# A change to a kernel

A Trainium2 kernel in raw Bass. Each change is traced through the code before it is run; then its result is given, and at the end why.

## The inputs

From the reference program:

~~~python
D_MODEL = 1024
BATCH = 1
SEQ = 512
DEPTH = 1
N_META = 16
EPS = 1e-6
POOL_WINDOWS = (2, 4, 8, 16)
N_POOL_GROUPS = 4
D_POOL = D_MODEL // 2
POOL_GROUP = D_POOL // N_POOL_GROUPS
N_HEADS = 8
D_LAT = D_MODEL // 8
N_IDX_HEADS = 8
D_IDX = 32
INDEX_SCALE = (N_IDX_HEADS ** -0.5) * (D_IDX ** -0.5)
ATTN_SCALE = D_LAT ** -0.5
Q_BLOCK = 128
TOP_K_MAX = 256
D_CONV = D_MODEL // 2
CONV_WIDTH = 3
N_BRANCH = 3
D_FF = -(-8 * D_MODEL // (3 * 256)) * 256
SPLITS = (D_POOL, N_HEADS * D_LAT, D_LAT, N_IDX_HEADS * D_IDX, D_IDX,
          N_IDX_HEADS, D_CONV, D_CONV, D_CONV, N_BRANCH * D_MODEL)
N_IN = sum(SPLITS)
PLE_DIM = 256
HEAD_DIM = 64
FOX_HEADS = 8
SB_HEADS = 8
FOX_WIDTH = FOX_HEADS * HEAD_DIM
SB_WIDTH = SB_HEADS * HEAD_DIM
D_FF_2 = 2816
FORGET_BIAS_INIT = 2.0
IN_SIZES = (FOX_WIDTH, FOX_WIDTH, FOX_WIDTH, FOX_HEADS, SB_WIDTH, SB_WIDTH, SB_WIDTH, D_MODEL, D_MODEL)
IN_WIDTH = 3 * FOX_WIDTH + FOX_HEADS + 3 * SB_WIDTH + 2 * D_MODEL
def setup_inputs(seed=0):
    out = dict(first_inputs(seed))
    for name, value in second_inputs(seed + 1).items():
        if name != "x":
            out[name + "_2"] = value
    return out
def setup_inputs(seed=0):
    import zlib
    import numpy as np
    out = dict(_drawn_inputs(seed))
    spreads = {}
    factors = {'b_gate': 8.0,
     'kv_norm_g': 3.856,
     'ffn1_norm_2': 2.801,
     'forget_bias_2': 45.992,
     'q_norm_2': 8.0,
     'k_norm_2': 8.0,
     'ffn2_norm_2': 3.363,
     'ple_norm_2': 54.576}
    for name, (base, spread) in spreads.items():
        noise = np.random.default_rng([zlib.crc32(name.encode()), seed]).standard_normal(out[name].shape)
        drawn = base * np.exp(spread * noise) if base else spread * noise
        out[name] = __import__('jax').numpy.asarray(drawn.astype(out[name].dtype))
    for name, factor in factors.items():
        out[name] = (out[name] * factor).astype(out[name].dtype)
    return out
~~~

## The kernel

This version passes the check below. Parts that the changes do not touch are left out, as marked.

~~~python
from contextlib import ExitStack
import concourse.bass as bass
from concourse import mybir
F32 = mybir.dt.float32
F32R = mybir.dt.float32r
ACT = mybir.ActivationFunctionType
ALU = mybir.AluOpType
AX = mybir.AxisListType
P = 128
D = 1024
DK = D // P
T = 512
META = 16
TM = T + META
HALF = TM // 2
QB = T // P
# ... lines 17 to 19 left out
HEADS = 8
D_LAT = 128
ATTN_SCALE = D_LAT ** -0.5
D_IDX = 32
# ... lines 24 to 27 left out
HEAD_DIM = 64
DOWN_K = (8, 8, 6)
NEG = -1.0e30
SEL_LO = 32
UNITS = 4
# ... lines 33 to 35 left out
KW = D_IDX + HEADS
S_FQ, S_FK, S_FV, S_FL, S_SQ, S_SK, S_SV, S_GF, S_GS = 0, 512, 1024, 1536, 1544, 2056, 2568, 3080, 4104
C_LAT, C_QI, C_Q, C_U, C_CC, C_CU, C_CB, C_AC, C_B, C_O = 0, 1, 2, 6, 8, 10, 12, 14, 26, 34
# ... lines 39 to 41 left out
C_PG, C_PP, N_CHUNKS = 169, 173, 174
V_N1, V_N2, V_FIN, V_F1, V_MX, V_F2, V_PL, V_BG, V_PS, V_CW, V_KV, V_QN, V_KN, V_ROWS, V_FP = (
    0, 8, 16, 24, 32, 40, 48, 56, 80, 84, 96, 97, 98, 99, 99)
SB_STEPS, _n = [], 0
for _third in range(48):
# ... lines 47 to 52 stand in the diff
    return t[:, n, :] if isinstance(n, int) else t[:, bass.ds(n, 1), :].rearrange("p o t -> p (o t)")
def col(t, n):
    return t[:, n:n + 1] if isinstance(n, int) else t[:, bass.ds(n, 1)]
def build(nc, I, out):
    with ExitStack() as ctx:
        def sb(name, shape, dt=F32):
            return ctx.enter_context(nc.sbuf_tensor(name, shape, dt))
        def sem(name):
            return ctx.enter_context(nc.semaphore(name))
        hT = sb("hT", [P, DK, TM])
        xh = sb("xh", [P, DK, TM], F32R)
        xl = sb("xl", [P, DK, TM], F32R)
# ... lines 65 to 68 left out
        rt = sb("rt", [P, TM])
        sq = sb("sq", [P, TM])
        ssum = sb("ssum", [P, TM])
        vec = sb("vec", [P, V_ROWS + DK])
        ident = sb("ident", [P, P])
        identr = sb("identr", [P, P], F32R)
        ones = sb("ones", [P, P])
# ... lines 76 to 80 left out
        eps = sb("eps", [P, 1])
        wi = sb("wi", [P, QB, HEADS])
# ... lines 83 to 91 left out
        def at(name, off, shape, dt=F32):
            n = 1
            for s in shape[1:]:
                n *= s
            assert off + n <= arena_cols, name
            return nc.alloc_sbuf_tensor_at(name, shape, dt, offset=start + 4 * off)
# ... lines 98 to 104 left out
        cT = at("cT", 0, [P, TM])
        ctok = at("ctok", 528, [P, QB + 1, P])
        qT = at("qT", 1168, [P, HEADS, T])
        ath = at("ath", 1168, [P, HEADS, T], F32R)
        sc = at("sc", 5264, [P, QB, TM])
        ah = at("ah", 7376, [P, 4, T], F32R)
        al = at("al", 9424, [P, 4, T], F32R)
        coh = at("coh", 11472, [P, 4, T], F32R)
# ... lines 113 to 119 stand in the diff
        u = at("u", 19760, [P, 4, TM])
        pooled = at("pooled", 15568, [P, 4, T])
        win = at("win", 17616, [P, 2, TM])
        cc = at("cc", 18672, [P, 4, TM])
# ... lines 124 to 165 left out
        ps = ctx.enter_context(nc.psum_tensor("ps", [P, 8, 512], F32))
        raw_in = [sem("raw_in0"), sem("raw_in1")]
        raw_taken = sem("raw_taken")
        w_hi = sem("w_hi")
        w_lo = sem("w_lo")
        tile_done = sem("tile_done")
        acc_free = sem("acc_free")
        consts, ones_done = sem("consts"), sem("ones_done")
        x_in, vec_in, misc_in = sem("x_in"), sem("vec_in"), sem("misc_in")
        x_turned, x_copied, vec_turned, vec_done = sem("x_turned"), sem("x_copied"), sem("vec_turned"), sem("vec_done")
        sq_done, ssum_done, xh_done, x_split = sem("sq_done"), sem("ssum_done"), sem("xh_done"), sem("x_split")
# ... lines 177 to 183 stand in the diff
        pooled_done, mix_done, ah_done, a_split = sem("pooled_done"), sem("mix_done"), sem("ah_done"), sem("a_split")
        co_done, coh_done, co_split = sem("co_done"), sem("coh_done"), sem("co_split")
        sig_done, mul_done, m_done, mh_done, m_split = (
            sem("sig_done"), sem("mul_done"), sem("m_done"), sem("mh_done"), sem("m_split"))
        silu_done, h_done, h_hi, h_split = sem("silu_done"), sem("h_done"), sem("h_hi"), sem("h_split")
        xn_done, gain_done = sem("xn_done"), sem("gain_done")
        sq2_done, ssum2_done, ms2_done, rt2_done = sem("sq2_done"), sem("ssum2_done"), sem("ms2_done"), sem("rt2_done")
        att = {k: {n: sem(f"{k}_{n}") for n in (
            "lg_ready", "mx_done", "lg_read", "exp_done", "p_ready", "pt_ready", "pt_copy_a", "pt_copy_d", "pv_ready", "hi_done",
            "y_split")} for k in ("dsa", "fox", "sb")}
        hq_done, hq_ss, hq_rt, hq_out = sem("hq_done"), sem("hq_ss"), sem("hq_rt"), sem("hq_out")
        rtok_turned, rtok_done = sem("rtok_turned"), sem("rtok_done")
        fz_done, ft_done, f_done, f_hi, f_lo, sel_done = (
            sem("fz_done"), sem("ft_done"), sem("f_done"), sem("f_hi"), sem("f_lo"), sem("sel_done"))
        z_capped, sp_done = sem("z_capped"), sem("sp_done")
        p_in, p_turned, p_copied, ph_done, p_split = (
            sem("p_in"), sem("p_turned"), sem("p_copied"), sem("ph_done"), sem("p_split"))
        o_done, o_turned, o_copied, o_out = sem("o_done"), sem("o_turned"), sem("o_copied"), sem("o_out")
        def bank(c, t):
            return 4 * (c % 2) + 2 * t
        def n_cols(c):
            if c == C_LAT:
                return DK * (P + KW)
            if c == C_FL:
                return DK * HEADS
            for d in C_D:
                if d <= c < d + 12 and (c - d) % 3 == 2:
                    return DOWN_K[2] * CW
# ... lines 212 to 217 stand in the diff
        block = ctx.enter_context(nc.Block())
        @block.sync
        def _(sp):
            def slot(c, k, w):
# ... lines 222 to 228 left out
            def square(c, w, at_col, per=0, i=None):
                s = slot(c, DK, CW)
                sel = slice(at_col, at_col + CW) if isinstance(at_col, int) else bass.ds(sp.snap(at_col), CW)
# ... lines 232 to 236 left out
            def ffn(f, gate, up, down):
                with sp.Fori(0, FK // 2) as i:
# ... lines 239 to 243 left out
                with sp.Fori(0, 2) as i:
                    for j in range(2):
                        sel = bass.ds(sp.snap(i * (2 * CW) + j * CW), CW)
                        for r, kn in enumerate(DOWN_K):
                            c = C_D[f] + 3 * j + r
                            s = slot(c, kn, CW)
                            k0, hk = sum(DOWN_K[:r]), kn // 2
# ... lines 251 to 314 left out
        def _(pool):
            pool.memset(ident[:], 0.0).then_inc(consts, 1)
# ... lines 317 to 321 left out
            pool.affine_select(out=ident[:], in_=ident[:], compare_op=ALU.not_equal, fill=1.0, base=0, **tri).then_inc(consts, 1)
# ... lines 323 to 327 left out
            def low(c, per=0, i=None):
                n = n_cols(c)
                pool.wait_ge(w_hi, lin(c + 1, per, i))
                pool.tensor_tensor(wlo[:, c % 2, 0:n], raw[:, c % 2, 0:n], whi[:, c % 2, 0:n].bitcast(F32),
                                   ALU.subtract).then_inc(w_lo, 1)
            def run(c0, c1, body):
                with pool.Fori(0, (c1 - c0) // body) as i:
                    for j in range(body):
                        low(c0 + j, body, i)
# ... lines 337 to 358 left out
        def _(pe):
# ... lines 360 to 366 left out
            def chunk(c, hi, lo, per=0, i=None, X=None, full=(False, False), widths=(P, P), between=None, steps=None, ready=None):
                s, w = c % 2, sum(widths)
                pe.wait_ge(w_lo, lin(c + 1, per, i))
                for t in range(2):
                    if c >= 2:
                        pe.wait_ge(acc_free, lin(2 * (c - 2) + t + 1, 2 * per, i))
                    b, m, o0 = bank(c, t), widths[t], sum(widths[:t])
                    for k in range(DK):
                        if X is not None:
                            x_ready(X, k, t)
                        if ready is not None and t == 0:
                            pe.wait_ge(m_split, ready + k + 1)
                        w_of = lambda wt: wt[:, s, w * k + o0:w * k + o0 + m]
                        if full[t]:
                            for z in range(2):
                                cs = slice(HALF * z, HALF * z + HALF)
                                mm = passes(ps[0:m, b + z, 0:HALF], s, w_of, hi[:, k, cs], lo[:, k, cs], k == 0, k == DK - 1)
                        else:
                            cs = slice(0, T) if hi.shape[2] == T else slice(META, TM)
# ... lines 386 to 393 stand in the diff
            def norm_sums(S, c):
                pe.wait_ge(ssum_done, 9 * (S + 1))
                if S == 0:
                    for z in range(2):
                        mm = pe.matmul(ps[:, 5 + 2 * z, 0:HALF], ones[:], ssum[:, HALF * z:HALF * z + HALF], start=True, stop=True)
                else:
                    mm = pe.matmul(ps[:, bank(c + 1, 0) + 1, :], ones[:], ssum[:, META:TM], start=True, stop=True)
                if S == 2:
                    pe.wait_ge(ssum2_done, 9)
                    mm = pe.matmul(ps[:, bank(c + 1, 1) + 1, :], ones[:], ssum2, start=True, stop=True)
                mm.then_inc(ss_done, 1)
            def pair(c, hi_a, lo_a, hi_b, lo_b, per, i):
                s = c % 2
                pe.wait_ge(w_lo, lin(c + 1, per, i))
                for t in range(2):
                    pe.wait_ge(acc_free, lin(2 * (c - 2) + t + 1, 2 * per, i))
                    for z, (h, l) in enumerate(((hi_a, lo_a), (hi_b, lo_b))):
                        for k in range(4):
                            o = CW * (4 * z + k) + P * t
                            mm = passes(ps[:, bank(c, t) + z, :], s, lambda wt: wt[:, s, o:o + P],
                                        h[:, k, :], l[:, k, :], k == 0, k == 3)
                    mm.then_inc(tile_done, 1)
            def ffn(f, S, X):
# ... lines 417 to 423 left out
                with pe.Fori(0, 2) as i:
                    for j in range(2):
                        for r, kn in enumerate(DOWN_K):
                            cr, k0 = c + 3 * j + r, sum(DOWN_K[:r])
                            pe.wait_ge(w_lo, lin(cr + 1, 6, i))
                            if j == 0:
                                pe.wait_ge(h_split, FK * f + k0 + kn)
                            for t in range(2):
                                if r == 0:
                                    pe.wait_ge(acc_free, lin(2 * (c - 2 + j) + t + 1, 4 * j + 2 * t + 6, i))
                                for k in range(kn):
                                    o = CW * k + P * t
                                    mm = passes(ps[:, bank(c + j, t), :], cr % 2, lambda wt: wt[:, cr % 2, o:o + P],
                                                fh[:, k0 + k, :], fl[:, k0 + k, :], r == 0 and k == 0, r == 2 and k == kn - 1)
                                mm.then_inc(tile_done, 1)
            pe.wait_ge(consts, 9)
            pe.wait_ge(vec_in, 16 * 15)
            pe.transpose(ps[:, 7, 0:V_ROWS], vt[:], ident[0:V_ROWS, 0:V_ROWS]).then_inc(vec_turned, 1)
            pe.wait_ge(x_in, 32)
            for n in range(DK):
# ... lines 444 to 446 left out
                for q in range(QB):
                    pe.transpose(ps[:, b, P * q:P * q + P], xt[:, q, P * n:P * n + P], ident[:])
                if n == 3:
                    pe.wait_ge(vec_done, 1)
                pe.transpose(ps[:, b + 1, 0:META], mt[:, P * n:P * n + P], ident[0:META, 0:META]).then_inc(x_turned, 1)
# ... lines 452 to 491 stand in the diff
            pe.wait_ge(acc_free, 2 * C_CB)
            for g in range(4):
                pe.wait_ge(pooled_done, g + 1)
                pe.matmul(ps[:, 2 * g + 1, :], pwt[:, g, :], pooled[:, g, :], start=True, stop=True).then_inc(mix_done, 1)
            chunk(C_CB + 1, xh, xl)
            with pe.Fori(0, 2) as i:
                for q in range(2):
                    c = C_AC + 3 * q
                    chunk(c, xh, xl, 6, i)
                    chunk(c + 1, xh, xl, 6, i)
# ... lines 502 to 505 left out
            def attention(A, read, scores, key_tiles, value_piece, bank_left, extra=0):
# ... lines 507 to 510 left out
                def step(n):
                    if n + 2 < QB * HEADS:
                        qk(n + 2)
                    h, q = divmod(n, QB)
                    if n < QB * HEADS:
                        pe.wait_ge(A["p_ready"], n + 1)
                        if n >= 1:
                            pe.wait_ge(A["pt_copy_a"], n)
                            if extra:
                                pe.wait_ge(A["pt_copy_d"], n)
                        key_tiles(n, q).then_inc(A["pt_ready"], 1)
                    if h >= 1:
                        if q == 0:
                            pe.wait_ge(A["pt_copy_a"], n)
                            if extra:
                                pe.wait_ge(A["pt_copy_d"], n)
                            bank_left(h - 1)
                        mm = value_piece(h - 1, q)
                        if q == QB - 1:
                            mm.then_inc(A["pv_ready"], 1)
                return qk, step
            A = att["dsa"]
            pe.wait_ge(acc_free, 2 * C_B)
            def dsa_scores(n):
# ... lines 535 to 537 left out
                mm = pe.matmul(ps[:, b, 0:min(w, 512)], qT[:, h, P * q:P * q + P], cT[:, 0:min(w, 512)], start=True, stop=True)
                if w > 512:
                    mm = pe.matmul(ps[:, b + 1, 0:w - 512], qT[:, h, P * q:P * q + P], cT[:, 512:w], start=True, stop=True)
# ... lines 541 to 546 left out
            def dsa_piece(h, q):
# ... lines 548 to 550 left out
                for j in ((0,), (1,), (2, 3))[q - 1]:
                    mm = pe.matmul(o[:, P * j:T], ctok[:, j, :], p[:, j, P * j:T], start=False, stop=j == QB - 1)
# ... lines 553 to 556 left out
            qk, step = attention(A, "mx_done", dsa_scores, dsa_turn, dsa_piece, dsa_split, extra=1)
# ... lines 558 to 577 left out
            pe.wait_ge(rs_done, 4)
            for q in range(QB):
                mm = pe.transpose(ps[:, 1, P * q:P * q + P], rs[:, META + P * q:META + P * q + P], ident[:])
            mm.then_inc(rtok_turned, 1)
            head_sums(0)
            head_sums(1)
            for n, c in ((2, C_FK), (4, C_FK + 1)):
                chunk(c, xh, xl)
                head_sums(n)
                head_sums(n + 1)
            def tokens(c, steps=None):
                s = c % 2
                pe.wait_ge(w_lo, c + 1)
                for t in range(2):
                    pe.wait_ge(acc_free, 2 * (c - 2) + t + 1)
                    for z in range(2):
                        q = 2 * t + z
                        o = ps[:, bank(c, t), CW * z:CW * z + CW]
                        for k in range(DK):
                            th, tl = (x[:, k, META + P * q:META + P * q + P] for x in (xh, xl))
                            ch, clo = (wt[:, s, CW * k:CW * k + CW] for wt in (whi, wlo))
                            pe.matmul(o, th, ch, start=k == 0, stop=False)
                            pe.matmul(o, th, clo, start=False, stop=False)
                            mm = pe.matmul(o, tl, ch, start=False, stop=k == DK - 1)
# ... lines 602 to 608 stand in the diff
                mm = passes(ps[0:HEADS, bank(C_FL, 0), :], 0, lambda wt: wt[:, C_FL % 2, HEADS * k:HEADS * k + HEADS],
                            xh[:, k, META:TM], xl[:, k, META:TM], k == 0, k == DK - 1)
            mm.then_inc(tile_done, 2)
            head_sums(6)
            head_sums(7)
            tokens(C_FV)
            tokens(C_FV + 1)
            F = att["fox"]
            def row(h):
                return HEAD_DIM * (h % 2)
            def fox_scores(n):
                h, q = divmod(n, QB)
# ... lines 621 to 626 left out
            def turn(n, q):
                for j in range(q + 1):
                    mm = pe.transpose(ps[:, 5, P * j:P * j + P], pu[:, n % UNITS, P * j:P * j + P], ident[:])
                return mm
# ... lines 631 to 641 left out
            qk, step = attention(F, "exp_done", fox_scores, turn, value_piece(vF), pair_split(F))
            pe.wait_ge(hq_out, 8)
            pe.wait_ge(f_lo, 1)
            pe.wait_ge(sel_done, 1)
            pe.wait_ge(rtok_done, 1)
            qk(0)
# ... lines 648 to 654 stand in the diff
                    tokens(c, steps=run)
            B = att["sb"]
            def sb_scores(n):
                h, q = divmod(n, QB)
# ... lines 659 to 663 left out
            qk, step = attention(B, "lg_read", sb_scores, turn, value_piece(vS), pair_split(B))
            pe.wait_ge(acc_free, 2 * C_SV)
            pe.wait_ge(F["exp_done"], QB * HEADS)
            qk(0)
            qk(1)
# ... lines 669 to 677 stand in the diff
                for q in range(2):
                    pair(C_MX + q, yfh, yfl, ysh, ysl, 2, i)
            with pe.Fori(0, 2) as i:
                for j in range(2):
                    chunk(C_O2 + j, m2h, m2l, 2, i, ready=DK)
            ffn(2, 4, 4)
            chunk(C_PG, xh, xl, X=5, between=lambda: norm_sums(5, C_PG))
            chunk(C_PG + 1, xh, xl)
            pe.wait_ge(p_in, 16)
            pe.wait_ge(rs_done, 6)
            for j in range(2):
                for q in range(QB):
                    mm = pe.transpose(ps[:, 1 + 2 * j, P * q:P * q + P], pt[:, q, P * j:P * j + P], ident[:])
                mm.then_inc(p_turned, 1)
            chunk(C_PG + 2, xh, xl)
            chunk(C_PG + 3, xh, xl)
# ... lines 694 to 696 left out
            def turn_back(n):
# ... lines 698 to 700 left out
                for q in range(QB):
                    mm = pe.transpose(ps[:, 2 * (n % 4), P * q:P * q + P], hT[:, n, META + P * q:META + P * q + P], ident[:])
                mm.then_inc(o_turned, 1)
            for n in range(DK):
                if n >= 4:
                    pe.wait_ge(acc_free, 2 * C_PP + n - 3)
                for k in range(2):
                    o = D * k + P * n
                    mm = passes(ps[:, 2 * (n % 4) + 1, :], 0, lambda wt: wt[:, C_PP % 2, o:o + P],
                                pTh[:, k, :], pTl[:, k, :], k == 0, k == 1)
                mm.then_inc(tile_done, 1)
# ... lines 712 to 716 left out
        def _(act):
# ... lines 718 to 727 left out
            def high(c, per=0, i=None):
                n = n_cols(c)
                act.wait_ge(raw_in[c % 2], raw_level(c, per, i))
                if c >= 2:
                    act.wait_ge(tile_done, lin(2 * (c - 1), 2 * per, i))
                act.activation(whi[:, c % 2, 0:n], raw[:, c % 2, 0:n], ACT.Copy).then_inc(w_hi, 1)
            def gained(n, gain, per=0, i=None, lo=META):
                nn = lin(n, per, i)
                act.activation(one(xh, nn)[:, lo:TM], one(hT, nn)[:, lo:TM], ACT.Copy,
                               scale=col(vec, lin(gain + n, per, i))).then_inc(xh_done, 1)
# ... lines 738 to 740 left out
            def square(n, per=0, i=None, lo=META):
                act.activation(sq[:, lo:TM], one(hT, lin(n, per, i))[:, lo:TM], ACT.Square).then_inc(sq_done, 1)
            def feed(S, n, gain, per=0, i=None):
# ... lines 744 to 748 left out
                if S == 2:
                    act.activation(sq2, one(hT, lin(n, per, i))[:, META:TM], ACT.Square,
                                   scale=col(vec, lin(V_FIN + n, per, i))).then_inc(sq2_done, 1)
            def root(S):
                act.wait_ge(ss_done, S + 1)
                if S == 0:
                    act.activation(rt[:, 0:HALF], ps[:, 5, 0:HALF], ACT.Sqrt, bias=eps[:], scale=1.0 / D)
                    act.activation(rt[:, HALF:TM], ps[:, 7, 0:HALF], ACT.Sqrt, bias=eps[:], scale=1.0 / D).then_inc(rt_done, 1)
                else:
                    c = {1: C_F[0], 2: C_F[1], 3: C_FQ, 4: C_F[2], 5: C_PG}[S]
                    act.activation(rt[:, META:TM], ps[:, bank(c + 1, 0) + 1, :], ACT.Sqrt,
                                   bias=eps[:], scale=1.0 / D).then_inc(rt_done, 1)
            def ffn(f, S, gain):
                c = C_F[f]
                def up(c, n, per=0, i=None):
# ... lines 764 to 767 left out
                    act.activation(one(fh, lin(n, per, i)), tmp[:, 3, :], ACT.Copy).then_inc(h_hi, 1)
                root(S)
                if f == 1:
                    act.wait_ge(ms2_done, 1)
                    act.activation(rt[:, META:TM], ssum2, ACT.Sqrt, bias=eps[:], scale=1.0 / D).then_inc(rt2_done, 1)
# ... lines 773 to 785 left out
            def project(c, S, gain):
                with act.Fori(0, 2) as i:
                    for j in range(2):
# ... lines 789 to 792 left out
                        high(c + j + 2, 2, i)
            act.wait_ge(vec_turned, 1)
            act.activation(vec[:, 0:V_ROWS], ps[:, 7, 0:V_ROWS], ACT.Copy).then_inc(vec_done, 1)
            act.wait_ge(vec_done, 1)
            for n in range(DK):
                act.wait_ge(x_turned, n + 1)
                act.activation(hT[:, n, META:TM], ps[:, 2 * (n % 4), :], ACT.Copy).then_inc(x_copied, 1)
                act.activation(hT[:, n, 0:META], ps[:, 2 * (n % 4) + 1, 0:META], ACT.Copy).then_inc(x_copied, 1)
                act.wait_ge(x_copied, 2 * n + 2)
                gained(n, V_N1, lo=0)
                if n == 0:
                    high(0)
            high(1)
            for n in range(DK):
                added(0, n)
                square(n, lo=0)
            act.wait_ge(ones_done, 1)
# ... lines 810 to 839 stand in the diff
                act.wait_ge(co_done, g + 1)
                act.activation(coh[:, g, :], co[:], ACT.Copy).then_inc(coh_done, 1)
            for g in range(4):
                act.wait_ge(mix_done, g + 1)
                act.activation(ah[:, g, :], ps[:, 2 * g + 1, :], ACT.Copy, scale=col(vec, V_PS + g)).then_inc(ah_done, 1)
            high(C_CB + 3)
            for g in range(2, 4):
                act.wait_ge(co_done, g + 1)
                act.activation(coh[:, g, :], co[:], ACT.Copy).then_inc(coh_done, 1)
            def gate(c, kind, q, bias, per, i):
                for t in range(2):
                    act.wait_ge(acc_free, lin(2 * c + t + 1, 2 * per, i))
                    g = tmp[:, 2 * kind + t, :]
                    b = {} if bias is None else {"bias": col(vec, lin(bias + 2 * q + t, 4, i))}
                    act.activation(g, g, ACT.Sigmoid, **b).then_inc(sig_done, 1)
            with act.Fori(0, 2) as i:
                for q in range(2):
                    c = C_AC + 3 * q
                    high(c + 2, 6, i)
                    gate(c, 0, q, V_BG, 6, i)
                    high(c + 3, 6, i)
# ... lines 861 to 866 left out
            def copy_turned(A, n, bank_no, turned):
# ... lines 868 to 871 left out
                act.activation(turned[h % 2][:, 0:q + 1, P * q:P * q + P],
                               ps[:, bank_no, 0:P * (q + 1)].rearrange("p (j t) -> p j t", j=q + 1),
                               ACT.Copy).then_inc(A["pt_copy_a"], 1)
            A = att["dsa"]
# ... lines 876 to 883 left out
            for n in range(QB * HEADS + QB):
# ... lines 885 to 888 left out
                if n % QB == QB - 1 and n >= QB:
                    h = n // QB - 1
                    act.wait_ge(A["pv_ready"], h + 1)
                    act.activation(ath[:, h, :], ps[:, 6 + h % 2, :], ACT.Copy).then_inc(A["hi_done"], 1)
            def merged(hi, n, t, buf, m0, per, i):
                act.wait_ge(m_done, lin(m0 + n, per, i))
                act.activation(one(hi, lin(n - 1, per, i)), buf, ACT.Copy).then_inc(mh_done, 1)
            with act.Fori(0, 4) as i:
                for t in range(2):
                    act.wait_ge(acc_free, lin(2 * C_B + t + 1, 4, i))
                    act.activation(tmpb[:, t, :], tmpb[:, t, :], ACT.Sigmoid,
                                   bias=col(vec, lin(V_BG + DK + t, 2, i))).then_inc(sig_done, 1)
# ... lines 901 to 909 left out
            def head_root(n):
                act.wait_ge(hq_ss, n + 1)
                act.activation(rtq[:, n % 4, :], ps[:, 5 + 2 * (n % 2), :], ACT.Sqrt, bias=eps[:],
                               scale=1.0 / HEAD_DIM).then_inc(hq_rt, 1)
# ... lines 914 to 941 left out
            F = att["fox"]
# ... lines 943 to 965 left out
            B = att["sb"]
# ... lines 967 to 1023 left out
        def _(dve):
            steps = [0]
            def link(ins):
                ins.then_inc(dve_seq, 1)
                steps[0] += 1
                dve.wait_ge(dve_seq, steps[0])
            def stt(o, a, s, b, op0, op1):
                return dve.scalar_tensor_tensor(o, a, s, b, op0, op1)
# ... lines 1032 to 1051 left out
            def root(S):
                lo = 0 if S == 0 else META
                dve.wait_ge(rt_done, S + 1)
                dve.reciprocal(rs[:, lo:TM], rt[:, lo:TM]).then_inc(rs_done, 1)
                dve.wait_ge(rs_done, S + 1)
            def closing_root():
# ... lines 1058 to 1061 left out
                dve.tensor_tensor(ssum2, ssum2, ps[:, bank(C_F[1] + 1, 1) + 1, :], ALU.mult).then_inc(ms2_done, 1)
                for n in range(DK):
                    x = hT[:, n, META:TM]
                    stt(x, x, vec[:, V_FIN + n:V_FIN + n + 1], r, ALU.mult, ALU.mult).then_inc(xn_done, 1)
# ... lines 1066 to 1068 left out
                dve.tensor_tensor(rsx, rsx, r, ALU.mult).then_inc(rs_done, 1)
                dve.wait_ge(rs_done, 3)
            rsx = rs[:, META:TM]
            rs2 = rs[:].rearrange("p (z t) -> p z t", z=2)
            def done(c, t, per=0, i=None):
                dve.wait_ge(tile_done, lin(2 * c + t + 1, 2 * per, i))
            def scaled(o, c, t, per=0, i=None):
                done(c, t, per, i)
                dve.tensor_tensor(o, ps[0:o.shape[0], bank(c, t), :], rsx[0:o.shape[0]], ALU.mult).then_inc(acc_free, 1)
            def scaled_full(o, c, t):
                done(c, t)
                m, b = o.shape[0], bank(c, t)
                dve.tensor_tensor(o.rearrange("p (z t) -> p z t", z=2), ps[0:m, b:b + 2, 0:HALF], rs2[0:m],
                                  ALU.mult).then_inc(acc_free, 1)
            def update(n, b, factor, inc, per=0, i=None):
                x = one(hT, lin(n, per, i))[:, META:TM]
                stt(x, ps[:, b, :], factor, x, ALU.mult, ALU.add).then_inc(acc_free, inc)
            def ffn(f, S, factor, gain):
# ... lines 1087 to 1091 left out
                with dve.Fori(0, FK // 2) as i:
                    for j in range(2):
# ... lines 1094 to 1098 left out
                        dve.tensor_tensor(tmp[:, 3, :], tmp[:, 1, :], tmp[:, 2, :], ALU.mult).then_inc(h_done, 1)
                        dve.wait_ge(h_hi, lin(n + 1, 2, i))
                        nn = lin(j, 2, i)
                        dve.tensor_tensor(one(fl, nn), tmp[:, 3, :], one(fh, nn).bitcast(F32), ALU.subtract).then_inc(h_split, 1)
# ... lines 1103 to 1115 left out
            def project(c, S, gain):
                clear(S)
                with dve.Fori(0, 2) as i:
                    for j in range(2):
                        for t in range(2):
                            n = 2 * j + t
                            done(c + j, t, 2, i)
                            update(n, bank(c + j, t), 1.0, 1, 4, i)
                            dve.wait_ge(acc_free, lin(2 * (c + j) + t + 1, 4, i))
                            feed(S, n, gain, 4, i)
            dve.memset(eps[:], EPS)
            dve.memset(ones[:], 1.0).then_inc(ones_done, 1)
            clear(0)
            dve.wait_ge(consts, 9)
            dve.tensor_copy(identr[:], ident[:])
            dve.tensor_scalar(causalr[:], causal[:], -1.0, None, ALU.mult)
            dve.tensor_copy(strictr[:], strict[:])
            dve.wait_ge(vec_done, 1)
            dve.tensor_tensor(vec[:, V_FP:V_FP + DK], vec[:, V_FIN:V_FIN + DK], vec[:, V_F1:V_F1 + DK], ALU.mult).then_inc(gain_done, 1)
            dve.wait_ge(gain_done, 1)
            for n in range(DK):
                split(0, n, V_N1, lo=0)
            for n in range(DK):
                add_square(0, n, lo=0)
# ... lines 1140 to 1171 stand in the diff
                    for _ in range(TOP_K // 8):
                        link(dve.max(m8[:], s))
                        link(dve.match_replace(s, m8[:], s, TAKEN))
                        yield
                    link(dve.tensor_scalar(s, s, TAKEN, NEG, ALU.not_equal, ALU.mult))
                    link(dve.tensor_tensor(diag, diag, causal[:], ALU.add))
                    yield
            steps_of_search = search()
# ... lines 1180 to 1188 stand in the diff
                    dve.wait_ge(pooled_done, g)
                for d in range(g + 1):
                    sh, lo = 1 << d, (2 << d) - 1
                    nxt = win[:, d % 2, :]
                    link(dve.tensor_tensor(nxt[:, lo:TM], cur[:, lo:TM], cur[:, lo - sh:TM - sh], ALU.add))
                    cur = nxt
                stt(pooled[:, g, :], cur[:, META:TM], 1.0 / (2 << g), u[:, g, META:TM], ALU.mult, ALU.subtract).then_inc(pooled_done, 1)
            for j in range(2):
                for t in range(2):
                    scaled_full(u[:, 2 * j + t, :], C_U + j, t)
                some_search(5)
                dve.wait_ge(acc_free, 2 * (C_U + j) + 2)
# ... lines 1201 to 1203 left out
            for j in range(2):
                for t in range(2):
                    scaled_full(cc[:, 2 * j + t, :], C_CC + j, t)
                some_search(7)
            for j in range(2):
                for t in range(2):
# ... lines 1210 to 1213 left out
                    link(dve.tensor_scalar(cy[:, g, :], cv[:, META - 2:TM - 2], vec[:, V_CW + g:V_CW + g + 1], None, ALU.mult))
                    for r in (1, 2):
                        w = V_CW + 4 * r + g
                        link(stt(cy[:, g, :], cv[:, META - 2 + r:TM - 2 + r], vec[:, w:w + 1], cy[:, g, :], ALU.mult, ALU.add))
                some_search(5)
            def gated_conv(c):
                for t in range(2):
                    g = 2 * (c - C_CB) + t
# ... lines 1222 to 1225 left out
                    dve.tensor_tensor(co[:], co[:], cy[:, g, :], ALU.mult).then_inc(co_done, 1)
                    dve.wait_ge(coh_done, g + 1)
                    dve.wait_ge(co_done, g + 1)
                    dve.tensor_tensor(col_[:, g, :], co[:], coh[:, g, :].bitcast(F32), ALU.subtract).then_inc(co_split, 1)
            gated_conv(C_CB)
            for g in range(4):
                dve.wait_ge(ah_done, g + 1)
                stt(al[:, g, :], ps[:, 2 * g + 1, :], vec[:, V_PS + g:V_PS + g + 1], ah[:, g, :].bitcast(F32),
                    ALU.mult, ALU.subtract).then_inc(a_split, 1)
# ... lines 1235 to 1247 stand in the diff
                        dve.wait_ge(sig_done, lin(4 * q + 2 + t + 1, 8, i))
                        dve.tensor_tensor(tmp[:, t, :], tmp[:, t, :], ps[:, b, :], ALU.mult).then_inc(mul_done, 1)
                        dve.tensor_tensor(tmp[:, 2 + t, :], tmp[:, 2 + t, :], ps[:, b + 1, :], ALU.mult).then_inc(acc_free, 1)
                        dve.wait_ge(mul_done, lin(2 * q + t + 1, 4, i))
# ... lines 1252 to 1257 stand in the diff
                dve.tensor_scalar(probs, probs, rden[:, n:n + 1], None, ALU.mult).then_inc(A["p_ready"], 1)
            A = att["dsa"]
            def dsa_unit(n):
                w, b = META + P * (n % QB + 1), 2 * (n % 2)
# ... lines 1262 to 1265 left out
                dve.tensor_tensor_reduce(lm[:, n % 2, 0:w], logits, sc[:, n % QB, 0:w], -1.0, 3.0e38, ALU.add, ALU.min,
                                         nmx[:, n:n + 1]).then_inc(A["mx_done"], 1)
            def dsa_meta(n):
                h, q = divmod(n, QB)
# ... lines 1270 to 1276 left out
            for n in range(QB * HEADS + QB):
# ... lines 1278 to 1283 left out
                if n % QB == QB - 1 and n >= QB:
                    h = n // QB - 1
                    dve.wait_ge(A["hi_done"], h + 1)
                    dve.tensor_tensor(atl[:, h, :], ps[:, 6 + h % 2, :], ath[:, h, :].bitcast(F32),
                                      ALU.subtract).then_inc(A["y_split"], 1)
            def merged(lo_part, hi_part, buf, n, m0, per, i):
                nn = lin(n, per, i)
                dve.wait_ge(mh_done, lin(m0 + n + 1, per, i))
                dve.tensor_tensor(one(lo_part, nn), buf, one(hi_part, nn).bitcast(F32), ALU.subtract).then_inc(m_split, 1)
            with dve.Fori(0, 4) as i:
                for t in range(2):
                    scaled(tmpb[:, t, :], C_B, t, 2, i)
                for t in range(2):
# ... lines 1297 to 1299 left out
                    dve.tensor_tensor(g, g, ps[:, bank(C_B + 1, t), :], ALU.mult).then_inc(acc_free, 1)
                    dve.wait_ge(acc_free, lin(2 * (C_B + 1) + t + 1, 4, i))
                    dve.tensor_tensor(g, g, one(msum, lin(t, 2, i)), ALU.add).then_inc(m_done, 1)
# ... lines 1303 to 1312 left out
            def head_normed(n):
# ... lines 1314 to 1319 left out
                stt(dst[:, n % 4, :], qs[:, n % 4, :], vec[:, g:g + 1], r, ALU.mult, ALU.mult).then_inc(hq_out, 1)
# ... lines 1321 to 1343 left out
            dve.tensor_tensor(fz[:], ps[0:HEADS, bank(C_FL, 0), :], rsx[0:HEADS], ALU.mult).then_inc(acc_free, 2)
# ... lines 1345 to 1357 left out
            F = att["fox"]
# ... lines 1359 to 1389 left out
            B = att["sb"]
# ... lines 1391 to 1465 left out
~~~

## The check

Each version is built for the chip and then run in the instruction-level simulator with its race detector on. The run must end, and the outputs must be finite and agree with the reference within bounds. A version can fail by a data race, a semaphore race, a deadlock, NaN or inf, wrong values, a read of memory that it has not written, or a refusal by the build. The simulator fills memory that was never written with NaN and refuses most reads of bytes that still belong to an earlier tile.

## Change 1, to the kernel above

~~~diff
--- before.py
+++ after.py
@@ -47,6 +47,9 @@
     _k = 1 if _third < 18 or _third % 3 != 1 and _third < 42 or _third in (44, 47) else 0
     SB_STEPS.append(range(_n, _n + _k))
     _n += _k
+SCORES = [(q, h, k0, min(k0 + w, META + P * (q + 1)))
+          for q in range(QB) for w in [META + P * (q + 1) if q < QB - 1 else HALF]
+          for h in range(HEADS) for k0 in range(0, META + P * (q + 1), w)]
 def lin(value, per=0, i=None):
     return value if i is None else i * per + value
 def one(t, n):
@@ -113,7 +116,9 @@
         col_ = at("col_", 13520, [P, 4, T], F32R)
         cl = at("cl", 15568, [P, TM])
         kw = at("kw", 16096, [KW, TM])
-        kiT = at("kiT", 16624, [P, TM])
+        qst = at("qst", 7376, [3 * D_IDX, HEADS, T], F32R)
+        kst = at("kst", 11472, [3 * D_IDX, TM], F32R)
+        qih = at("qih", 12000, [P, 2, T], F32R)
         qiT = at("qiT", 17152, [P, 2, T])
         rl = at("rl", 18176, [P, 2, TM])
         rc = at("rc", 19232, [P, TM])
@@ -177,7 +182,8 @@
         ss_done, rt_done, rs_done = sem("ss_done"), sem("rt_done"), sem("rs_done")
         dve_seq = sem("dve_seq")
         act_seq = sem("act_seq")
-        ki_rep, wi_turned, wi_done = sem("ki_rep"), sem("wi_turned"), sem("wi_done")
+        ks_hi, ks_lo, qi_hi, qst_hi, qst_lo, wi_turned, wi_done = (
+            sem("ks_hi"), sem("ks_lo"), sem("qi_hi"), sem("qst_hi"), sem("qst_lo"), sem("wi_turned"), sem("wi_done"))
         s_ready, relu_done, score_acc = sem("s_ready"), sem("relu_done"), sem("score_acc")
         csq_done, css_done, crt_done, c_done, c_turned, ctok_done = (
             sem("csq_done"), sem("css_done"), sem("crt_done"), sem("c_done"), sem("c_turned"), sem("ctok_done"))
@@ -212,6 +218,8 @@
             return CH
         def raw_level(c, per, i):
             return lin(32 * (c // 2 + 1), 16 * per, i)
+        def score_bank(n):
+            return 2 * (n % 4) + 1
         kin = "(k p) n -> p k n"
         w1 = I["w_in"][0].rearrange(kin, p=P)
         w2 = I["w_in_2"][0].rearrange(kin, p=P)
@@ -386,8 +394,8 @@
                             mm = passes(ps[0:m, b, :], s, w_of, hi[:, k, cs], lo[:, k, cs], k == 0, k == DK - 1)
                         if k == DK - 1:
                             mm.then_inc(tile_done, 1)
-                        if steps and k in THIRDS:
-                            steps(3 * t + THIRDS.index(k))
+                        if steps:
+                            steps(t, k)
                     if t == 0 and between:
                         between()
             THIRDS = (2, 5, DK - 1)
@@ -452,40 +460,45 @@
             pe.wait_ge(x_copied, 12)
             chunk(C_LAT, xh, xl, X=0, full=(True, True), widths=(P, KW))
             chunk(C_QI, xh, xl, between=lambda: norm_sums(0, C_QI))
-            chunk(C_Q, xh, xl)
-            pe.wait_ge(acc_free, 2)
-            for q in range(QB):
-                mm = pe.transpose(ps[:, 1, HEADS * q:HEADS * q + HEADS], kw[D_IDX:KW, META + P * q:META + P * q + P],
-                                  ident[D_IDX:KW, D_IDX:KW])
-            mm.then_inc(wi_turned, 1)
-            pe.wait_ge(ki_rep, 64)
-            pe.wait_ge(acc_free, 2 * C_QI + 2)
-            pe.wait_ge(wi_done, 1)
-            for n in range(QB * HEADS):
-                q, h = divmod(n, HEADS)
-                wq = (META + P * (q + 1)) // 2
-                g = D_IDX * (h % 4)
-                if n >= 2:
-                    pe.wait_ge(relu_done, n - 1)
+            def latent_sums():
+                pe.wait_ge(csq_done, 1)
                 for z in range(2):
-                    mm = pe.matmul(ps[:, 4 + 2 * (n % 2) + z, 0:wq], qiT[g:g + D_IDX, h // 4, P * q:P * q + P],
-                                   kiT[g:g + D_IDX, wq * z:wq * z + wq], start=True, stop=True)
-                mm.then_inc(s_ready, 1)
-            pe.wait_ge(csq_done, 1)
-            pe.wait_ge(acc_free, 2 * C_Q + 1)
-            for z in range(2):
-                mm = pe.matmul(ps[:, z, 0:HALF], ones[:], sq[:, HALF * z:HALF * z + HALF], start=True, stop=True)
-            mm.then_inc(css_done, 1)
-            pe.wait_ge(relu_done, QB * HEADS)
-            chunk(C_Q + 1, xh, xl)
-            pe.wait_ge(c_done, 1)
-            for q in range(QB):
-                pe.transpose(ps[:, 5, P * q:P * q + P], cT[:, META + P * q:META + P * q + P], ident[:])
-            pe.transpose(ps[0:META, 7, 0:P], cT[:, 0:META], ident[:]).then_inc(c_turned, 1)
-            chunk(C_Q + 2, xh, xl)
-            chunk(C_Q + 3, xh, xl)
+                    mm = pe.matmul(ps[:, 5 + 2 * z, 0:HALF], ones[:], sq[:, HALF * z:HALF * z + HALF], start=True, stop=True)
+                mm.then_inc(css_done, 1)
+                for q in range(QB):
+                    mm = pe.transpose(ps[:, 1, HEADS * q:HEADS * q + HEADS], kw[D_IDX:KW, META + P * q:META + P * q + P],
+                                      ident[D_IDX:KW, D_IDX:KW])
+                mm.then_inc(wi_turned, 1)
+            chunk(C_Q, xh, xl, between=latent_sums)
+            def score(n):
+                q, h, k0, k1 = SCORES[n]
+                if n >= 4:
+                    pe.wait_ge(relu_done, n - 3)
+                pe.matmul(ps[:, score_bank(n), 0:k1 - k0], qst[:, h, P * q:P * q + P], kst[:, k0:k1],
+                          start=True, stop=True).then_inc(s_ready, 1)
+            for j in range(3):
+                def run(t, k):
+                    n = DK * (2 * j + t - 1) + k
+                    if n == 0:
+                        pe.wait_ge(qst_hi, 8)
+                        pe.wait_ge(qst_lo, 4)
+                        pe.wait_ge(ks_hi, 2)
+                        pe.wait_ge(ks_lo, 1)
+                        pe.wait_ge(wi_done, 1)
+                        pe.wait_ge(crt_done, 1)
+                    if 0 <= n < len(SCORES):
+                        score(n)
+                chunk(C_Q + 1 + j, xh, xl, steps=run)
+            def turn_latents():
+                pe.wait_ge(relu_done, len(SCORES))
+                pe.wait_ge(c_done, 1)
+                for q in range(QB):
+                    pe.transpose(ps[:, 5, P * q:P * q + P], cT[:, META + P * q:META + P * q + P], ident[:])
+                pe.transpose(ps[0:META, 7, 0:P], cT[:, 0:META], ident[:]).then_inc(c_turned, 1)
+            pe.wait_ge(relu_done, len(SCORES) - 2)
+            chunk(C_U, xh, xl, full=(True, True), between=turn_latents)
             pe.wait_ge(ctok_done, 2)
-            for c in range(C_U, C_CB):
+            for c in range(C_U + 1, C_CB):
                 chunk(c, xh, xl, full=(True, True))
             chunk(C_CB, xh, xl)
             pe.wait_ge(misc_in, 32)
@@ -602,7 +615,7 @@
                             if z and k == DK - 1:
                                 mm.then_inc(tile_done, 1)
                             if steps and (z, k) in ((0, 4), (1, 2), (1, DK - 1)):
-                                steps(3 * t + ((0, 4), (1, 2), (1, DK - 1)).index((z, k)))
+                                steps(t, THIRDS[((0, 4), (1, 2), (1, DK - 1)).index((z, k))])
             pe.wait_ge(w_lo, C_FL + 1)
             pe.wait_ge(acc_free, 2 * (C_FL - 2) + 1)
             for k in range(DK):
@@ -648,7 +661,9 @@
             qk(1)
             for j in range(6):
                 c = C_SQ + j
-                run = lambda third: step(6 * j + third)
+                def run(t, k):
+                    if k in THIRDS:
+                        step(6 * j + 3 * t + THIRDS.index(k))
                 if c < C_SV:
                     chunk(c, xh, xl, steps=run)
                 else:
@@ -669,9 +684,10 @@
             pe.wait_ge(acc_free, 2 * C_GF)
             pe.wait_ge(F["y_split"], 4)
             for j in range(8):
-                def run(third):
-                    for n in SB_STEPS[6 * j + third]:
-                        step(n)
+                def run(t, k):
+                    if k in THIRDS:
+                        for n in SB_STEPS[6 * j + 3 * t + THIRDS.index(k)]:
+                            step(n)
                 chunk(C_GF + j, xh, xl, steps=run)
             pe.wait_ge(B["y_split"], 4)
             with pe.Fori(0, 2) as i:
@@ -810,30 +826,34 @@
             root(0)
             high(C_LAT + 2)
             act.wait_ge(acc_free, 2 * C_LAT + 2)
-            for g in range(4):
-                act.dma_start(kiT[D_IDX * g:D_IDX * g + D_IDX, :], kw[0:D_IDX, :]).then_inc(ki_rep, 16)
             act.activation(sq[:], cl[:], ACT.Square).then_inc(csq_done, 1)
+            for z in range(2):
+                act.activation(kst[D_IDX * z:D_IDX * z + D_IDX, :], kw[0:D_IDX, :], ACT.Copy).then_inc(ks_hi, 1)
             high(C_QI + 2)
+            act.wait_ge(acc_free, 2 * C_QI + 2)
+            act.activation(qih[:], qiT[:], ACT.Copy).then_inc(qi_hi, 1)
+            for part in (0, 2):
+                for g in range(4):
+                    act.activation(qst[D_IDX * part:D_IDX * part + D_IDX, g:HEADS:4, :],
+                                   qiT[D_IDX * g:D_IDX * g + D_IDX, :, :], ACT.Copy).then_inc(qst_hi, 1)
+            act.wait_ge(css_done, 1)
+            act.wait_ge(rs_done, 1)
+            act.activation(rt[:, 0:HALF], ps[:, 5, 0:HALF], ACT.Sqrt, bias=eps[:], scale=1.0 / D_LAT)
+            act.activation(rt[:, HALF:TM], ps[:, 7, 0:HALF], ACT.Sqrt, bias=eps[:], scale=1.0 / D_LAT).then_inc(crt_done, 1)
             high(C_Q + 2)
-            for n in range(QB * HEADS):
-                q = n // HEADS
-                wq = (META + P * (q + 1)) // 2
+            for n, (q, h, k0, k1) in enumerate(SCORES):
                 act.wait_ge(s_ready, n + 1)
                 if n >= 2:
                     act.wait_ge(score_acc, n - 1)
-                b = 4 + 2 * (n % 2)
-                act.activation(rl[:, n % 2, 0:2 * wq].rearrange("p (z k) -> p z k", z=2), ps[:, b:b + 2, 0:wq],
-                               ACT.Relu).then_inc(relu_done, 1)
-            act.wait_ge(css_done, 1)
-            act.activation(rt[:].rearrange("p (z t) -> p z t", z=2), ps[:, 0:2, 0:HALF], ACT.Sqrt,
-                           bias=eps[:], scale=1.0 / D_LAT).then_inc(crt_done, 1)
-            high(C_Q + 3)
+                act.activation(rl[:, n % 2, 0:k1 - k0], ps[:, score_bank(n), 0:k1 - k0], ACT.Relu).then_inc(relu_done, 1)
+                if n % (2 * DK) == DK - 1:
+                    high(C_Q + 3 + n // (2 * DK))
             act.wait_ge(c_turned, 1)
             act.activation(ctok[:, 0:QB, :].rearrange("p q d -> p (q d)"), ps[:, 5, :], ACT.Copy).then_inc(ctok_done, 1)
             act.activation(ctok[0:META, QB, :], ps[0:META, 7, 0:P], ACT.Copy).then_inc(ctok_done, 1)
             act.dma_start(pwt[:], I["pool_w"][0].rearrange("g c d -> c g d")).then_inc(misc_in, 16)
             act.dma_start(fbias[:], I["forget_bias_2"][0].rearrange("(h o) -> h o", o=1)).then_inc(misc_in, 16)
-            for c in range(C_Q + 2, C_CB):
+            for c in range(C_U, C_CB):
                 high(c + 2)
             high(C_CB + 2)
             for g in range(2):
@@ -1140,32 +1160,38 @@
             root(0)
             scaled_full(cl[:], C_LAT, 0)
             scaled_full(kw[:], C_LAT, 1)
+            dve.wait_ge(acc_free, 2 * C_LAT + 2)
+            dve.wait_ge(ks_hi, 1)
+            dve.tensor_tensor(kst[2 * D_IDX:3 * D_IDX, :], kw[0:D_IDX, :], kst[0:D_IDX, :].bitcast(F32), ALU.subtract).then_inc(ks_lo, 1)
             for t in range(2):
                 scaled(qiT[:, t, :], C_QI, t)
-            def query(c):
-                for t in range(2):
-                    done(c, t)
-                    stt(qT[:, 2 * (c - C_Q) + t, :], ps[:, bank(c, t), :], ATTN_SCALE, rsx, ALU.mult, ALU.mult).then_inc(acc_free, 1)
-            query(C_Q)
+            dve.wait_ge(acc_free, 2 * C_QI + 2)
+            dve.wait_ge(qi_hi, 1)
+            for g in range(4):
+                r = slice(D_IDX * g, D_IDX * g + D_IDX)
+                dve.tensor_tensor(qst[D_IDX:2 * D_IDX, g:HEADS:4, :], qiT[r, :, :], qih[r, :, :].bitcast(F32),
+                                  ALU.subtract).then_inc(qst_lo, 1)
+            def query(c, t):
+                done(c, t)
+                stt(qT[:, 2 * (c - C_Q) + t, :], ps[:, bank(c, t), :], ATTN_SCALE, rsx, ALU.mult, ALU.mult).then_inc(acc_free, 1)
+            query(C_Q, 0)
             dve.wait_ge(wi_turned, 1)
             dve.tensor_scalar(wi[:].rearrange("p q h -> p (q h)"), ps[:, 1, 0:QB * HEADS], INDEX_SCALE, None,
                               ALU.mult).then_inc(wi_done, 1)
             dve.wait_ge(wi_done, 1)
-            for n in range(QB * HEADS):
-                q, h = divmod(n, HEADS)
-                w = META + P * (q + 1)
+            query(C_Q, 1)
+            def add_score(n):
+                q, h, k0, k1 = SCORES[n]
+                r, a = rl[:, n % 2, 0:k1 - k0], sc[:, q, k0:k1]
                 dve.wait_ge(relu_done, n + 1)
                 if h == 0:
-                    dve.tensor_scalar(sc[:, q, 0:w], rl[:, n % 2, 0:w], wi[:, q, h:h + 1], None, ALU.mult).then_inc(score_acc, 1)
+                    dve.tensor_scalar(a, r, wi[:, q, h:h + 1], None, ALU.mult).then_inc(score_acc, 1)
                 else:
                     dve.wait_ge(score_acc, n)
-                    stt(sc[:, q, 0:w], rl[:, n % 2, 0:w], wi[:, q, h:h + 1], sc[:, q, 0:w], ALU.mult, ALU.add).then_inc(score_acc, 1)
-            dve.wait_ge(crt_done, 1)
-            link(dve.reciprocal(rc[:], rt[:]))
-            stt(cT[:], cl[:], vec[:, V_KV:V_KV + 1], rc[:], ALU.mult, ALU.mult).then_inc(c_done, 1)
-            dve.wait_ge(score_acc, QB * HEADS)
+                    stt(a, r, wi[:, q, h:h + 1], a, ALU.mult, ALU.add).then_inc(score_acc, 1)
             def search():
                 for q in range(QB):
+                    dve.wait_ge(score_acc, max(n for n in range(len(SCORES)) if SCORES[n][0] == q) + 1)
                     w = META + P * (q + 1)
                     s, diag = sc[:, q, 0:w], sc[:, q, w - P:w]
                     link(stt(diag, causal[:], -TAKEN / -NEG, diag, ALU.mult, ALU.add))
@@ -1180,9 +1206,17 @@
             def some_search(n):
                 for _ in range(n):
                     next(steps_of_search, None)
-            for c in range(C_Q + 1, C_U):
-                query(c)
-                some_search(10)
+            for j in range(3):
+                for t in range(2):
+                    for n in range(max(DK * (2 * j + t - 1), 0), DK * (2 * j + t)):
+                        add_score(n)
+                    query(C_Q + 1 + j, t)
+                    if j == 0 and t == 0:
+                        dve.wait_ge(crt_done, 1)
+                        link(dve.reciprocal(rc[:], rt[:]))
+                        stt(cT[:], cl[:], vec[:, V_KV:V_KV + 1], rc[:], ALU.mult, ALU.mult).then_inc(c_done, 1)
+                    if j:
+                        some_search(2)
             def pool_group(g):
                 cur = u[:, g, :]
                 if g:
@@ -1235,13 +1269,13 @@
             some_search(5)
             gated_conv(C_CB + 1)
             dve.wait_ge(co_split, 4)
-            some_search(1000)
-            with dve.Fori(0, 2) as i:
+            for i in range(2):
                 for q in range(2):
                     c = C_AC + 3 * q
                     for kind in range(2):
                         for t in range(2):
                             scaled(tmp[:, 2 * kind + t, :], c + kind, t, 6, i)
+                        some_search(2)
                     for t in range(2):
                         done(c + 2, t, 6, i)
                         b = bank(c + 2, t)
@@ -1252,6 +1286,8 @@
                         dve.wait_ge(acc_free, lin(2 * (c + 2) + t + 1, 12, i))
                         dve.tensor_tensor(one(msum, lin(2 * q + t, 4, i)), tmp[:, t, :], tmp[:, 2 + t, :], ALU.add).then_inc(m_done, 1)
                     dve.wait_ge(m_done, lin(2 * q + 2, 4, i))
+                    some_search(2)
+            some_search(1000)
             def normalise(A, n, probs):
                 dve.wait_ge(A["exp_done"], n + 1)
                 link(dve.reciprocal(rden[:, n:n + 1], den[:, n:n + 1]))
~~~

### Trace

1. Hunks in order.
 - `SCORES`: list of (q, h, k0, k1).
 - Arena: drops `kiT`, adds `qst` at 7376, `kst` at 11472, `qih` at 12000.
 - Semaphores: drops `ki_rep`, adds five.
 - `score_bank(n)` = 2*(n%4)+1.
 - PE `chunk` and `tokens` call `steps(t, k)`; the fox and sb callers adapt.
 - PE scores move inside chunks C_Q+1..C_Q+3; latent sums move into C_Q, latent transposes into C_U.
 - ACT builds `kst`, `qih`, `qst`; the latent root moves earlier; `high` calls interleave with relus.
 - DVE builds the low parts, splits `query` by tile, interleaves `add_score` and search, and unrolls the C_AC loop.

2. `SCORES`. Widths for q=0,1,2 are 144, 272, 400, eight entries each; q=3 uses 264 with k0=0 and 264, sixteen entries. The total is 40. The PE index `DK * (2 * j + t - 1) + k` gives -8..-1, 0..7, 8..15, 16..23, 24..31, 32..39, so each score is issued once. The DVE ranges match tile by tile. The widest output is 400 fp32, 1600 bytes, inside one 2 KiB bank.

3. Arena. `qst` takes 8*512=4096 columns, 7376..11472; `kst` 11472..12000; `qih` 12000..13024. They start after `sc` (5264+2112=7376) and lie over `ah`, `al`, `coh`. Do the later owners arrive before the last read? ACT writes `coh` after it has waited `s_ready` 40, and after `co_done` from DVE, whose `qih` reads precede it. `ah` follows `mix_done`, later on PE than every score; `al` follows `ah_done`. Ordered. Any staging tensors placed here in the left-out lines cannot be checked; the printed x and vec staging reads are finished through `x_turned` and `vec_turned`, which ACT waits for.

4. Split operands. ACT waits `acc_free` 2, so `kw` is written, then writes `kst[0:32]` and `kst[32:64]` as rounded high parts. DVE waits `ks_hi` 1 and writes `kst[64:96]`; both inputs start at partition 0, so the Trainium skill's hazard of two SBUF inputs in different quadrants does not arise. For `qst`, ACT writes parts 0 and 2 and DVE writes part 1 as `qiT[r] - qih[r]`, inputs in the same quadrant. The product is qhi*khi + qlo*khi + qhi*klo, the usual three terms. `g:HEADS:4` selects heads g and g+4, matching t=h//4. PE waits 8, 4, 2, 1, equal to the increments. All 96 rows are written before use.

5. First PSUM use in C_Q. C_Q writes banks 0 and 2. `latent_sums` writes 5, 7 and 1. Could `root(0)` still be reading 5 and 7? `csq_done` is issued by ACT after `acc_free` 2, which DVE gives after `rt_done` 1. Bank 1 held the second half of C_LAT tile 0, freed by the same `acc_free`. `kw` is also complete through that chain, and `sq` through `csq_done`. ACT reads 5 and 7 after `css_done`, on the last sum matmul; PE matmuls complete in program order. `rt` is overwritten only after `rs_done` 1.

6. Score banks 1, 3, 5, 7 against chunk banks 4, 6, 0, 2, 4, 6. The first score waits `wi_done` (bank 1) and `crt_done` (banks 5, 7); bank 3 was released by `acc_free` 2, already awaited in C_Q. At n=4 PE waits `relu_done` 1, so bank 1 has been read; at n=39 it waits 36, covering score 35 in bank 7. The open accumulation groups lie in even banks, so the score's `start=True` clears none of their bits.

7. Transition to C_U. It writes banks 0,1 then 2,3. `relu_done` 38 covers scores 36 and 37, in banks 1 and 3. Scores 38 and 39 occupy 5 and 7; `turn_latents` waits 40 before writing them. C_U+1, using 4..7, waits `ctok_done` 2. No bank is shared without a wait.

8. Can the engines lock? ACT order: high(2), squares and `kst`, high(3), `qih` and `qst`, root, high(4), relus. high(3) needs `tile_done` 4, which PE gives in C_QI; DVE's `ks_hi` wait is met before that. `css_done` needs C_Q tile 0, hence high(2), already issued. high(4) needs `tile_done` 6; C_Q tile 1 needs only `acc_free` 2. After relu 7 comes high(5), needing 8; chunk C_Q+1's last matmul increments before score 7 is issued. After relu 23 comes high(6), needing 10, equally met; after relu 39 high(7), needing 12. Then high(8) onward. Every chunk has exactly one `high`, each before PE needs it.

9. DVE progress. `query(C_Q+1, 0)` waits `tile_done` 7, issued before any score. Then `crt_done`, `rc`, `cT`. Adds 0..7 precede `query(C_Q+1, 1)`: PE needs `relu_done` up to 3 for score 6, and ACT needs `score_acc` from those same adds, so tile 1 finishes. Is `acc_free` order kept? The sequence is cl, kw, qiT twice, then queries in tile order, matching the chunk thresholds. `rl[n%2]` is rewritten only after `score_acc` n-1.

10. Search on incomplete scores. The new wait takes 8, 16, 24 or 40. The first call comes after 16 adds and advances q=0. Only six yields occur before all 40 adds are issued, the last of them with 32 adds done. Hanging would need q=0, 1 and 2 finished in six yields. Each q yields `TOP_K // 8` plus one; the `TOP_K` line is left out, but a search that short would need a `TOP_K` of 8 or less, at odds with the 1000-step flush and the budgets of 10 in the old code.

11. Reused scratch. `win` (17616..18672) covers parts of `qiT` and `rl`, and `pooled` covers `cl` and `kw`. ACT's `qiT` reads reach DVE through `qst_hi`, PE, `s_ready` and `relu_done`; PE's `kw` reads through `wi_turned`. All `rl` writes precede `relu_done` 40, awaited in add 39.

12. C_AC unrolled: `lin` with integer i gives the same levels, and `one` accepts an integer. The search in the loop touches `sc`, `m8` and `dve_seq`, linked by the Python count. `some_search(1000)` still precedes the first `sc` consumer. `THIRDS` mapping yields the same unit numbers 3*t+index in fox, tokens and sb.

13. Weighing. No fault is found in the printed lines. The riskiest new access is the score writes into 1, 3, 5, 7 during open chunks; `pe.wait_ge(relu_done, n - 3)` with the initial `wi_done` and `crt_done` closes it. Residual doubt is hidden staging in the arena, and the fp32r split near the top-k threshold. The forecast is a pass.

Verdict before the run: it passes the check (chance of passing: 84 in 100).

### Result

The version passed the check.

## Why change 1 passed

A near version failed with a data race:

~~~text
PsumBankConflict: PSUM bank conflict (core 0): Activation READ(ps) and the earlier PE WRITE(ps) both use PSUM bank 1, partitions 0-31, and nothing orders them: the earlier instruction is PE instruction #436 and engine Activation is only synchronized with PE instructions through #413.
Prior Instruction I-1638 :  PE Matmult out=[dt.float32@ps_set+512:[[4096, 128], [1, 264]]] in=[dt.float32r@xl_set+792:[[4224, 128], [1, 264]], dt.float32r@whi_set+256:[[4096, 128], [1, 128]]] start_tensor_calc=False stop_tensor_calc=False tile_size=(128, 128) tile_position=(0, 0) 
[cut]
~~~

From that version to this one:

~~~diff
--- before.py
+++ after.py
@@ -496,4 +496,5 @@
                     pe.transpose(ps[:, 5, P * q:P * q + P], cT[:, META + P * q:META + P * q + P], ident[:])
                 pe.transpose(ps[0:META, 7, 0:P], cT[:, 0:META], ident[:]).then_inc(c_turned, 1)
+            pe.wait_ge(relu_done, len(SCORES) - 2)
             chunk(C_U, xh, xl, full=(True, True), between=turn_latents)
             pe.wait_ge(ctok_done, 2)
~~~

The riskiest point is the change from scores to `chunk(C_U, xh, xl, full=(True, True), between=turn_latents)`. Full tile 0 writes banks 0 and 1, and `score_bank(36)` is 1. The last score's `relu_done` wait, at n=39, is for 36, so it covers only scores 0 to 35. The other waits do not help. `w_lo` 7 needs `high(6)`, which ACT issues after relu 23, and `acc_free` 9 follows only add 15 on DVE. `turn_latents` waits for 40, but `between` runs only after tile 0.

`pe.wait_ge(relu_done, len(SCORES) - 2)` waits for 38, so ACT has read scores 36 and 37.

The near version lacks that line. Its message names a PE write at `ps_set+512`, bank 1, with `xl_set+792` and `whi_set+256`. Those offsets are k=1, second half, first 128 weight columns, which fits C_U tile 0, the first chunk after the scores. The reader is cut; it is likely the `ACT.Relu` of score 36.

The rule comes from the message: the two accesses share a bank and nothing orders them. The Trainium skill's PSUM page asks for semaphore guards by bank × quadrant and reports `PSUM_COLLISION` otherwise. Harm from the near version on a chip is likely, but not run.

The trace in hindsight. Step 7 decided it: it gave banks 0, 1, 2 and 3 to C_U, placed scores 36 and 37 in banks 1 and 3, and closed them with `relu_done` 38. Step 13 weighed another access, the score writes, and `pe.wait_ge(relu_done, n - 3)` does close that one; but that line alone does not make C_U wait for the read of score 36, as the near version's run shows.

Step 10 is false in "a search that short would need a `TOP_K` of 8 or less". At 8 each q yields twice, six in all, so q=3 is entered on the seventh call, after all 40 adds; only values below 8 hang. Its dismissal rests on the left-out `TOP_K` line, and step 3 leaves hidden staging open. In the simulator the result settles both, and the top-k doubt for these inputs.

To carry over. When work in spare PSUM banks is interleaved with chunks, work out which of its last units no later unit waits for, and check that the next full-width chunk waits, before its first tile, for the readers of those in the banks that this tile writes, since a wait in `between` comes only after that tile.
